# A change to a kernel

A Trainium2 kernel in Tile. Each change is traced through the code before it is run; then its result is given, and at the end why.

## The inputs

From the reference program:

~~~python
D_MODEL = 1024
BATCH = 1
SEQ = 512
DEPTH = 2
DEC_BATCH = 1
DEC_SEQ = 256
PAST_LEN = 128
HEAD_DIM = 64
A_WIDTH = D_MODEL // 2
A_HEADS = A_WIDTH // HEAD_DIM
B_WIDTH = D_MODEL - A_WIDTH
IN_AB = 3 * A_WIDTH + 3 * B_WIDTH
DILATED_BRANCHES = ((128, 1), (512, 4), (2048, 16))
CONV_WIDTH = 3
ROPE_THETA = 500000.0
ROPE_DIM = HEAD_DIM // 4
RWKV_HEAD = 64
RWKV_HEADS = D_MODEL // RWKV_HEAD
DECAY_LORA = 64
AAA_LORA = 64
GATE_LORA = 128
GN_EPS = 64e-5
N_MEM = 256
CA_HEADS = 4
CA_HEAD_DIM = D_MODEL // CA_HEADS
FF_RAW = -(-8 * D_MODEL // 3)
D_FF = -(-FF_RAW // 256) * 256
N_EVEN = (DEPTH + 1) // 2
N_ODD = DEPTH // 2
RMS_EPS = 1e-6
NEG_INF = -1e30
kernel_name = 'hybrid_dilated_conv_rwkv7_encoder'
~~~

The reference program's inputs, by name, type and shape:

~~~text
x_prompt: float32 [1, 512, 1024]
x_sample: float32 [1, 256, 1024]
mem_prompt: float32 [1, 256, 1024]
mem_sample: float32 [1, 256, 1024]
norm_mix: float32 [2, 1024]
norm_cross: float32 [2, 1024]
norm_mem: float32 [2, 1024]
norm_ffn: float32 [2, 1024]
norm_final: float32 [1024]
ab_w_in: float32 [1, 1024, 3072]
ab_w_out: float32 [1, 1024, 1024]
ab_conv: float32 [1, 3, 512]
rw_mu: float32 [1, 6, 1024]
rw_wr: float32 [1, 1024, 1024]
rw_wk: float32 [1, 1024, 1024]
rw_wv: float32 [1, 1024, 1024]
rw_wo: float32 [1, 1024, 1024]
rw_w0: float32 [1, 2, 1024]
rw_w1: float32 [1, 2, 1024, 64]
rw_w2: float32 [1, 2, 64, 1024]
rw_a0: float32 [1, 2, 1024]
rw_a1: float32 [1, 2, 1024, 64]
rw_a2: float32 [1, 2, 64, 1024]
rw_g1: float32 [1, 1024, 128]
rw_g2: float32 [1, 128, 1024]
rw_kk: float32 [1, 1024]
rw_ka: float32 [1, 1024]
rw_rk: float32 [1, 16, 64]
rw_lnx_w: float32 [1, 1024]
rw_lnx_b: float32 [1, 1024]
ca_wq: float32 [2, 1024, 1024]
ca_wkv: float32 [2, 1024, 2048]
ca_wo: float32 [2, 1024, 1024]
ffn_wgu: float32 [2, 1024, 5632]
ffn_wdown: float32 [2, 2816, 1024]
~~~

## The kernel

This version passes the check below. Parts that the changes do not touch are left out, as marked.

~~~python
import copy
import itertools
from contextlib import ExitStack, contextmanager
import concourse.bass as bass
import concourse.tile as tile
from concourse import mybir
from concourse.masks import make_identity
F32 = mybir.dt.float32
F32R = mybir.dt.float32r
I32 = mybir.dt.int32
AF = mybir.ActivationFunctionType
OP = mybir.AluOpType
AX = mybir.AxisListType
PSUM = bass.MemoryType.PSUM
D = 1024
KT = 8
SP, SS = 512, 256
T = SP + SS
SEQS = ((0, SP), (SP, T))
NMEM = 256
DFF = 2816
RMS_EPS = 1e-6
NBIG = 4
FILL = ([1.2, 1.2] + [1.05] * 3 + [1.] * 3, [.9] * 2 + [1.] * 3 + [.5, 0.])
PIECE = {256: 2, 512: 1, 768: 8}
EARLY = 8
LATE = ((8, 16), (16, 22))
LAST = ((0, 8), (8, 16), (16, 20), (20, 22))
class Net:
    def __init__(self, ctx, tc, a, xs=None):
        self.ctx, self.tc, self.nc, self.a = ctx, tc, tc.nc, a
        nc = self.nc
        pool = lambda name, bufs=1, **kw: ctx.enter_context(tc.tile_pool(name=name, bufs=bufs, **kw))
        self.cst = pool("cst")
        self.tp = pool("tp", 2)
        self.W, self.seqs = T, SEQS
        self.slots, self.wide = None, False
        self.open_x()
        self.nmm = 2
        self.open_dense()
    def big(self, name):
        pool, n = self.bigs
        tag, n = ("t", n) if self.slots else ("i", self.small) if name in ("xi", "kvr", "e", "tab") else ("t", n)
        return pool.tile([128, self.W], F32, name=name, tag=tag, bufs=n)
    def at(self, n):
        f = copy.copy(self)
        f.W, f.seqs = n, ((0, n),)
        return f
    def sm(self, *shape):
        n = 1
        for s in shape:
            n *= s
        t = self.psm.tile([128, 512], F32, name="sm" if self.psm is not self.pmm else "mm")[:, :n]
        return t if len(shape) == 1 else t.rearrange("p (a b) -> p a b", b=shape[-1])
    def open_x(self, side="right"):
        self.res = self.tc.tile_pool(name="res", bufs=1, side=side, reuse_waits="tile")
        pool = self.res.__enter__()
        self.xt = pool.tile([128, KT, T], F32, name="x")
        self.x = [self.xt[:, m, :] for m in range(KT)]
    def save_x(self, to, q):
        s0, s1 = SEQS[q]
        for m in range(KT):
            self.nc.sync.dma_start(to[q][m], self.x[m][:, s0:s1])
    def of(self, q):
        s0, s1 = SEQS[q]
        f = self.at(s1 - s0)
        f.x = [x[:, s0:s1] for x in self.x]
        return f
    def normed_of(self, q):
        s0, s1 = SEQS[q]
        xs, rstd = self.normed
        return [(h[:, s0:s1], l[:, s0:s1]) for h, l in xs], rstd[:, s0:s1]
    def close_x(self):
        self.res.__exit__(None, None, None)
        self.x = None
    def open_dense(self, small=3):
        self.dn = ExitStack()
        pool = lambda name, bufs=1, **kw: self.dn.enter_context(self.tc.tile_pool(name=name, bufs=bufs, reuse_waits="tile", **kw))
        self.wp = pool("wp", 2)
        self.xsp = pool("xsp")
        self.nrm = pool("nrm")
        self.bigs, self.small = (pool("bigs"), NBIG), small
        self.open_psum()
    def open_psum(self):
        self.pd = ExitStack()
        pool = lambda name, bufs: self.pd.enter_context(self.tc.tile_pool(name=name, bufs=bufs, space=PSUM, reuse_waits="tile"))
        self.pmm = pool("pmm", self.nmm)
        self.psm = pool("psm", 2)
    def close_dense(self):
        self.pd.close()
        self.dn.close()
    @contextmanager
    def phase(self, name="ph"):
        with self.tc.tile_pool(name=name, bufs=1, reuse_waits="tile") as p:
            old, self.ph = getattr(self, "ph", None), p
            yield p
            self.ph = old
    def consts(self):
        nc, a = self.nc, self.a
        self.ident = self.cst.tile([128, 128], F32, name="ident")
        make_identity(nc, self.ident)
        self.ones = self.cst.tile([128, 1], F32, name="ones")
        nc.vector.memset(self.ones, 1.0)
        self.mhalf = self.cst.tile([128, 16], F32, name="mhalf")
        nc.vector.memset(self.mhalf, -0.5)
        self.col = param_columns()
        n = sum(VECTORS.values())
        self.par = self.cst.tile([128, n], F32, name="par")
        nc.sync.dma_start(self.par, a["par"])
        self.mu = self.cst.tile([128, 2, 48], F32, name="mu")
        m = self.par[:, self.col["rw_mu"]:self.col["rw_mu"] + 48]
        nc.gpsimd.tensor_scalar(self.mu[:, 0], m, -1.0, 1.0, op0=OP.mult, op1=OP.add)
        nc.gpsimd.tensor_scalar(self.mu[:, 1], m, 0.5, None, op0=OP.mult)
    def p(self, name, i, m):
        c = self.col[name] + i * 8 + m
        return self.par[:, c:c + 1]
    def load_x(self, srcs):
        self.first = {}
        for h in range(0, KT, 2):
            if h in (2, 4):
                self.first[256 * (4 - h)] = next(self.wcols(self.a["ab_w_in"][0], 0, 8, 256 * (4 - h), 128))
            for src, (s0, s1) in zip(srcs, SEQS):
                self.nc.sync.dma_start(self.xt[:, h:h + 2, s0:s1], src[h * 128:(h + 2) * 128, :].rearrange("(k p) t -> p k t", p=128))
    def rsqrt(self, v, n, eps, scale):
        w = self.tp.tile([128, 16], F32, name="rs_w")
        self.nc.vector.tensor_scalar(w[:, :n], v, scale, eps, op0=OP.mult, op1=OP.add)
        return self.rsqrt_of(w, n)
    def rsqrt_of(self, w, n):
        y = self.tp.tile([128, 16], F32, name="rs_y")
        self.nc.gpsimd.tensor_tensor(y[:, :n], w[:, :n], self.mhalf[:, :n], op=OP.pow)
        return y
    def spread(self, y, n):
        nc = self.nc
        bc = self.big("bc").rearrange("p (t c) -> p t c", c=128)
        nc.vector.tensor_copy(bc[:, :n], y[:, :n].unsqueeze(2).to_broadcast([128, n, 128]))
        w = self.W if self.slots else max(self.W, SP)
        r = self.nrm.tile([128, w], F32, name="rstd" if w > SP else "rstd5", bufs=1)[:, :self.W]
        for t0 in range(0, n, 4):
            k = min(4, n - t0)
            ps = self.sm(k * 128)
            for t in range(k):
# ... lines 142 to 144 left out
    def square(self, m, x, acc=None, quick=False):
        nc = self.nc
        if m == 0:
            acc = self.nrm.tile([128, self.W], F32, name="acc", bufs=1)
            nc.scalar.activation(acc, x, AF.Square)
        else:
            sq = self.big("sq")
            nc.scalar.activation(sq, x, AF.Square)
            if quick and m == KT - 1:
                return acc, sq
            nc.gpsimd.tensor_add(acc, acc, sq)
        return acc
    def rstd(self, acc, spread=True):
        nc, n = self.nc, self.W // 128
        ps = self.sm(8)
        acc = acc if type(acc) is tuple else (acc,)
        for t in range(n):
            for i, s in enumerate(acc):
                nc.tensor.matmul(ps[:, t:t + 1], lhsT=s[:, t * 128:(t + 1) * 128], rhs=self.ones,
                                 start=i == 0, stop=i == len(acc) - 1)
        y = self.rsqrt(ps[:, :n], n, RMS_EPS, 1.0 / D)
        return self.spread(y, n) if spread else y
    def pair(self, tag="xs", bufs=16):
        if not self.slots:
            pool = self.xsp if tag == "xs" else self.ph
            return [pool.tile([128, self.W], F32R, name=tag, bufs=bufs) for _ in range(2)]
        if self.W > 256:
            return [self.slot(n)[:, :512].bitcast(F32R) for n in "ab"]
        t = self.slot("b").bitcast(F32R)
        return t[:, :256], t[:, 256:512]
    def slot(self, n):
        return self.slots.tile([128, 514], F32, name="f" + n, bufs=8)
    def split(self, src, g=None, tag="xs", bufs=16):
        nc = self.nc
        hi, lo = self.pair(tag, bufs)
        if g is None:
            nc.scalar.copy(hi, src)
            nc.vector.tensor_sub(lo, src, hi.bitcast(F32))
        else:
            nc.scalar.activation(hi, src, AF.Copy, scale=g)
            nc.vector.scalar_tensor_tensor(lo, src, g, hi.bitcast(F32), op0=OP.mult, op1=OP.subtract)
        return hi, lo
    def norm_in(self, name, l):
        out, ps = [], None
        for m in range(KT):
            out.append(self.split(self.x[m], self.p(name, l, m)))
            ps = self.square(m, self.x[m], ps)
        return out, ps
    def kept(self, key, nk):
        if key not in self.lows:
            self.lows[key] = self.lowd.tile([128, nk, 128], F32, name="low%d" % len(self.lows))
        return self.lows[key]
    def wcols(self, w, r0, nk, c0, n, keep=None):
        if self.slots:
            t = self.wtiles([([w[r0:r0 + nk * 128, j:j + 128]], nk) for j in range(c0, c0 + n, 128)])
            for j in range(c0, c0 + n, 128):
                yield t
            return
        nc = self.nc
        W = min(n, 2048 // nk // 128 * 128)
        cw = min(W, 1024 // nk // 128 * 128)
        for g0 in range(c0, c0 + n, W):
            g = min(W, c0 + n - g0)
            raw = self.wp.tile([128, nk, W], F32, name="wraw", bufs=2)
            nc.sync.dma_start(raw[:, :, :g], w[r0:r0 + nk * 128, g0:g0 + g].rearrange("(k p) c -> p k c", p=128))
            for j in range(0, g, cw):
                m = min(cw, g - j)
                hi = self.wp.tile([128, nk, cw], F32R, name="whi", bufs=2)
                lo = self.wp.tile([128, nk, cw], F32R, name="wlo", bufs=2)
                nc.scalar.copy(hi[:, :, :m], raw[:, :, j:j + m])
                nc.vector.tensor_sub(lo[:, :, :m], raw[:, :, j:j + m], hi[:, :, :m].bitcast(F32))
                for i in range(0, m, 128):
                    if keep:
                        nc.sync.dma_start(self.kept((*keep, (g0 + j + i) // 128), nk), lo[:, :, i:i + 128].bitcast(F32))
                    yield [(hi[:, k, i:i + 128], lo[:, k, i:i + 128]) for k in range(nk)]
    def wtiles(self, seq):
        nc = self.nc
        pool = self.slots or self.ph
        def load():
            for parts, nk, *scale in seq:
                for k0 in range(0, nk, 4):
                    n = min(4, nk - k0)
                    raw = (self.slot("a")[:, :512].rearrange("p (k c) -> p k c", c=128) if self.wide else
                           pool.tile([128, 4, 128], F32, name="traw", bufs=2))
                    c = 0
                    for w in parts:
                        e = c + w.shape[1]
                        nc.sync.dma_start(raw[:, :n, c:e], w[128 * k0:128 * (k0 + n), :].rearrange("(k p) c -> p k c", p=128))
                        c = e
                    lows = scale if scale and len(scale[0].shape) == 3 else ()
                    for f in () if lows else scale:
                        nc.vector.tensor_mul(raw[:, :n], raw[:, :n], f[:, k0:k0 + n].unsqueeze(2).to_broadcast([128, n, 128]))
                    hi = pool.tile([128, 4, 128], F32R, name="thi", bufs=3)
                    lo = pool.tile([128, 4, 128], F32R, name="tlo", bufs=3)
                    nc.scalar.copy(hi[:, :n], raw[:, :n])
                    if lows:
                        nc.sync.dma_start(lo[:, :n].bitcast(F32), lows[0][:, k0:k0 + n])
                    else:
                        (nc.gpsimd if self.slots else nc.vector).tensor_sub(lo[:, :n], raw[:, :n], hi[:, :n].bitcast(F32))
                    yield [(hi[:, k, :], lo[:, k, :]) for k in range(n)]
        it = load()
        cur = next(it, None)
        while cur:
            nxt = next(it, None)
            yield from cur
            cur = nxt
    def abreast(self, ws, xs):
        ps = [self.pmm.tile([128, self.W], F32, name="mm") for _ in ws]
        for k in range(KT):
            for t, w in zip(ps, ws):
                self.mm(t, w[k:k + 1], xs[k:k + 1], k == 0, k == KT - 1)
        return ps
    def mm(self, ps, w, xs, start=True, stop=True):
        for _ in self.mms(ps, w, xs, start, stop):
            pass
    def products(self, ps, pairs):
        for k, (a, b) in enumerate(pairs):
            for j, (u, v) in enumerate(((0, 0), (0, 1), (1, 0))):
                self.nc.tensor.matmul(ps, lhsT=a[u], rhs=b[v], start=k == 0 and j == 0, stop=k == len(pairs) - 1 and j == 2)
    def mms(self, ps, w, xs, start=True, stop=True):
        nc = self.nc
        n = len(xs) if type(xs) is list else KT
        for k in range(n):
            xh, xl = xs[k] if type(xs) is list else next(xs)
            wh, wl = w[k] if type(w) is list else next(w)
            for s0, s1 in self.seqs:
                nc.tensor.matmul(ps[:, s0:s1], lhsT=wh, rhs=xh[:, s0:s1], start=start and k == 0, stop=False)
                nc.tensor.matmul(ps[:, s0:s1], lhsT=wh, rhs=xl[:, s0:s1], start=False, stop=False)
                nc.tensor.matmul(ps[:, s0:s1], lhsT=wl, rhs=xh[:, s0:s1], start=False, stop=stop and k == n - 1)
            if (k + 1) % PIECE[self.W] == 0 and k + 1 < n:
                yield
    def ffn(self, l, given=None, groups=((0, 8), (8, 16), (16, 22)), keep=None, outs=None):
        nc = self.nc
        gu, dn = self.a["ffn_wgu"][l], self.a["ffn_wdown"][l]
        c = 128 * groups[0][0]
        low = ("gu",) if given else None
        pre = ahead(self.wcols(gu, 0, 8, c, 256, low), self.wcols(gu, 0, 8, DFF + c, 256, low))
        first = None
        if given:
            xs, rstd = given
        else:
            xs, acc = self.norm_in("norm_ffn", l)
            first = self.abreast([next(w) for w in pre], xs)
            rstd = self.rstd(acc)
            self.normed = xs, rstd
        for h0, h1 in groups:
            hid = []
            for j in range(h0, h1, 2):
                if j != groups[0][0]:
                    pre = [self.wcols(gu, 0, 8, j * 128, 256, low), self.wcols(gu, 0, 8, DFF + j * 128, 256, low)]
                wg, wu = pre
                for i in range(2):
                    pg, pu = first or (None, None)
                    if not first:
                        pg = self.pmm.tile([128, self.W], F32, name="mm")
                        self.mm(pg, next(wg), xs)
                    g = self.big("g")
                    nc.vector.tensor_mul(g, pg, rstd)
                    th = self.big("th")
                    nc.scalar.activation(th, g, AF.Tanh, scale=0.5)
                    if not first:
                        pu = self.pmm.tile([128, self.W], F32, name="mm")
                        self.mm(pu, next(wu), xs)
                    first = None
                    u = self.big("u")
                    nc.vector.scalar_tensor_tensor(u, pu, 0.5, rstd, op0=OP.mult, op1=OP.mult)
                    nc.vector.tensor_mul(u, u, g)
                    nc.vector.scalar_tensor_tensor(u, th, 1.0, u, op0=OP.add, op1=OP.mult)
                    if keep is None:
                        hid.append(self.split(u, tag="hid"))
                    else:
                        hid.append(self.at(SP).split(u[:, :SP], tag="hid"))
                        f = self.at(SS)
                        f.ph = self.hs
                        keep.append(f.split(u[:, SP:], tag="hs", bufs=2 * (h1 - h0)))
            if h1 == DFF // 128 and outs:
                self.ffn_end(l, hid, outs)
            else:
                (self if keep is None else self.of(0)).ffn_down(l, h0, hid, low and ("dn", h0))
    def ffn_down(self, l, h0, hid, low=None):
        n = len(hid)
        for m, w in enumerate(self.wcols(self.a["ffn_wdown"][l], h0 * 128, n, 0, D, low)):
            ps = self.pmm.tile([128, self.W], F32, name="mm")
            self.mm(ps, w, hid)
            self.nc.vector.tensor_add(self.x[m], self.x[m], ps)
    def ffn_small(self, l, x, hid, part, h):
# ... lines 331 to 333 left out
        xs, acc = self.norm_in("norm_ffn", l)
# ... lines 335 to 338 left out
        NH = DFF // 128
        ws = []
        for h0 in range(h, NH, 4):
            h1 = min(h0 + 4, NH)
            ws += [([gu[:, c:c + 128]], 8, self.lows["gu", c // 128]) for j in range(h0, h1) for c in (j * 128, DFF + j * 128)]
            g0 = max(g for g, _ in LATE if g <= h0)
            ws += [([dn[h0 * 128:h1 * 128, c:c + 128]], h1 - h0, self.lows["dn", g0, c // 128][:, h0 - g0:h1 - g0])
                   for c in range(0, D, 128)]
        ws = self.wtiles(ws)
        for h0 in range(h, NH, 4):
            h1 = min(h0 + 4, NH)
            for j in range(h0, h1):
                ps = self.pmm.tile([128, self.W], F32, name="mm")
# ... lines 352 to 359 left out
                ps = self.pmm.tile([128, self.W], F32, name="mm")
# ... lines 361 to 367 left out
            for m in range(KT):
                ps = self.pmm.tile([128, self.W], F32, name="mm")
# ... lines 370 to 389 left out
    def mem_kv(self, l):
# ... lines 391 to 393 left out
        for m in range(KT):
            t = self.slots.tile([128, 512], F32, name="traw", bufs=2) if self.slots else self.big("mst")
# ... lines 396 to 399 left out
        for m, w in enumerate(self.wcols(a["ca_wkv"][l], 0, 8, 0, 2 * D)):
            ps = self.pmm.tile([128, self.W], F32, name="mm")
# ... lines 402 to 412 left out
    def ca(self, l, kv):
        nc, a = self.nc, self.a
        KV = {}
        def load(h):
            for m in (2 * h, 2 * h + 1):
                for i, n in ((m, "K"), (KT + m, "V")):
                    t = self.at(512).big("kvr")
                    nc.sync.dma_start(t, self.kvd[l][i])
                    hl = [kv.tile([128, 512], F32R, name=n + s, bufs=2 if n == "K" else 3) for s in "hl"]
                    nc.scalar.copy(hl[0], t)
                    nc.gpsimd.tensor_sub(hl[1], t, hl[0].bitcast(F32))
                    KV[n, m] = hl
        wq, = ahead(self.wcols(a["ca_wq"][l], 0, 8, 0, D))
        xs, acc = self.norm_in("norm_cross", l)
        load(0)
        def query(h, st):
            st["q"] = []
            first = self.abreast([next(wq), next(wq)], xs) if h == 0 else None
            for i in range(2):
                if first:
                    ps = first[i]
                else:
                    ps = self.pmm.tile([128, T], F32, name="mm")
                    self.mm(ps, next(wq), xs)
                st["q"].append(self.split(ps, tag="q", bufs=6))
                yield
        def attend(h, st):
            q = st["q"]
            pT = [self.ph.tile([128, 2, T], F32R, name="pT" + s, bufs=1) for s in "hl"]
            def turn(p, t2):
                p2 = self.psm.tile([128, 2, 2, 128], F32, name="sm")
                for i in range(2):
                    for f in range(2):
                        nc.tensor.transpose(p2[:, f, i, :], p[:, i, f * 128:(f + 1) * 128], self.ident)
                hi, lo = cut(pT, slice(None), slice(t2 * 256, t2 * 256 + 256))
                p2 = p2.rearrange("p f i t -> p f (i t)")
                nc.scalar.copy(hi, p2)
                nc.vector.tensor_sub(lo, p2, hi.bitcast(F32))
            todo = None
            for t2 in range(3):
                s = t2 // 2
                ps = self.psm.tile([128, 2, NMEM], F32, name="sm")
# ... lines 455 to 458 left out
                mx = self.tp.tile([128, 2], F32, name="mx")
# ... lines 460 to 462 left out
                den = self.tp.tile([128, 2], F32, name="den")
# ... lines 464 to 476 left out
            for c in range(2):
                ps = self.pmm.tile([128, T], F32, name="mm")
                for s, (s0, s1) in enumerate(SEQS):
                    v = KV["V", 2 * h + c]
                    self.products(ps[:, s0:s1], [(cut(v, slice((2 * s + f) * 128, (2 * s + f + 1) * 128)),
                                                  cut(pT, f, slice(s0, s1))) for f in range(2)])
                st["o"].append(self.split(ps, tag="o", bufs=4))
                yield
        def out(h, st):
            for m, w in enumerate(self.wcols(a["ca_wo"][l], h * 256, 2, 0, D)):
                ps = self.pmm.tile([128, T], F32, name="mm")
                self.mm(ps, w, st["o"])
                nc.vector.tensor_add(self.x[m], self.x[m], ps)
                if m % 2:
                    yield
        st = [{} for _ in range(4)]
        weave((query(0, st[0]), 2))
        r16 = self.tp.tile([128, 8], F32, name="r16")
# ... lines 495 to 501 left out
    def mixer0_tables(self, pool):
        nc, a = self.nc, self.a
        BF, NS = mybir.dt.bfloat16, 896
        self.cnt = pool.tile([128, NS], BF, name="cnt")
        self.mask = pool.tile([128, NS], BF, name="mask")
        H = NS // 4
# ... lines 508 to 526 left out
    def mixer0(self):
        nc, a = self.nc, self.a
        w_in, w_out = a["ab_w_in"][0], a["ab_w_out"][0]
        shuf = list(range(8, 16)) + list(range(8)) + list(range(16, 32))
        xs = [self.split(x, self.p("norm_mix", 0, m)) for m, x in enumerate(self.x)]
        ps = None
        for m in range(KT):
            ps = self.square(m, self.x[m], ps, True)
        self.rot = [self.m0c.tile([128, SP], F32, name=f"rot{i}") for i in range(2)]
        for i in range(2):
            nc.sync.dma_start(self.rot[i], a["rot"][i])
        def product(col, tag="mm", **kw):
            ps = self.pmm.tile([128, T], F32, name=tag, **kw)
            self.mm(ps, next(self.wcols(w_in, 0, 8, col, 128)), xs)
            return ps
        def proj(col, scale=1.0):
            ps = early.pop(col, None) or product(col)
            z = self.big("z")
            nc.vector.scalar_tensor_tensor(z, ps, scale, rstd, op0=OP.mult, op1=OP.mult)
            return z
# ... lines 547 to 549 left out
        def rotary(z):
            r = self.big("r")
            nc.vector.stream_shuffle(r, z, shuf)
            for s0, s1 in SEQS:
                nc.vector.tensor_mul(r[:, s0:s1], r[:, s0:s1], self.rot[1][:, :s1 - s0])
                nc.gpsimd.tensor_mul(z[:, s0:s1], z[:, s0:s1], self.rot[0][:, :s1 - s0])
            nc.vector.tensor_add(z, z, r)
            return z
        def half(z, to, rest):
            for t, r, rows in zip(to, rest, heads):
                nc.scalar.copy(t[rows], z[rows])
                nc.gpsimd.tensor_sub(r[rows], z[rows], t[rows].bitcast(F32))
        def other(t, h, src):
            nc.sync.dma_start(t[heads[1 - h]].bitcast(F32), src)
        heads = [slice(0, 64), slice(64, 128)]
        def keys(p, o):
            z = rotary(proj(512 + p * 128))
            hi = [self.ph.tile([128, T], F32R, name="qk", bufs=12) for _ in heads]
            lo = [self.ph.tile([128, T], F32R, name="qk", bufs=12) for _ in heads]
            half(z, hi, lo)
            for h, rows in enumerate(heads):
                for t in (hi[h], lo[h]):
                    other(t, h, t[rows].bitcast(F32))
            o["k"] = list(zip(hi, lo))
            yield
            z = rotary(proj(p * 128, 0.125))
            o["q"] = [self.ph.tile([128, T], F32R, name="qk", bufs=12) for _ in heads]
# ... lines 577 to 580 left out
        def values(p, o):
            o["v"] = proj(1024 + p * 128)
            yield
        def turned(o):
            v = o["v"]
            V = o["V"] = [self.ph.tile([128, 6, 128], F32R, name="V" + s, bufs=1) for s in "hl"]
            for h in range(2):
                ps = self.psm.tile([128, 3, 128], F32, name="sm")
                for i in range(3):
                    nc.tensor.transpose(ps[:, i, :], v[:, (3 * h + i) * 128:(3 * h + i + 1) * 128], self.ident)
                hi, lo = cut(V, slice(3 * h, 3 * h + 3))
                nc.scalar.copy(hi, ps)
                nc.vector.tensor_sub(lo, ps, hi.bitcast(F32))
        def attend(p, o):
            q, k = o["q"], o["k"]
            py = self.pmm.tile([128, T], F32, name="py", bufs=1)
            def turn(e, pT, hs, s0, t, n):
                p2 = self.psm.tile([128, 4, 128], F32, name="sm")
                for i in range(n // 128):
                    nc.tensor.transpose(p2[:, i, :], e[:, i * 128:(i + 1) * 128], self.ident)
                hi, lo = cut(pT, slice(0, n // 128), slice(t % 2 * 128, t % 2 * 128 + 128))
                nc.scalar.copy(hi, p2[:, :n // 128])
                nc.vector.tensor_sub(lo, p2[:, :n // 128], hi.bitcast(F32))
                if t % 2:
                    c = s0 + t * 128 - 128
                    vs = slice(0, hs.stop)
                    self.products(py[vs, c:c + 256], [(cut(o["V"], s0 // 128 + i, vs), cut(pT, i)) for i in range(n // 128)])
            todo = None
            for h in (1, 0):
                hs = slice(64 * h, 64 * h + 64)
                for s0, s1 in SEQS:
                    n = s1 - s0
                    for t in range(n // 128):
                        if t % 2 == 0:
                            pT = [self.ph.tile([128, 4, 256], F32R, name="pT" + s, bufs=1) for s in "hl"]
                        off = 384 - 128 * t
                        ps = self.psm.tile([128, 512], F32, name="sm")
# ... lines 618 to 621 left out
                        mx = self.tp.tile([128, 1], F32, name="mx0")
                        nc.vector.tensor_tensor_reduce(e[:, :n], ps[:, :n], self.mask[:, off:off + n], -1.0, 3e38,
                                                       OP.add, OP.min, mx)
                        nc.scalar.activation(e[:, :n], e[:, :n], AF.Exp, bias=mx, scale=-1.0)
                        den = self.tp.tile([128, 1], F32, name="den0")
# ... lines 627 to 637 left out
        def conv(p, o):
# ... lines 639 to 643 left out
            yb = proj(1536 + p * 128)
            nc.vector.tensor_scalar_mul(h, u, self.cw(1, p))
            for s0, s1 in SEQS:
                for j, x, y in ((0, 0, 1), (2, 1, 0)):
                    to = h[:, s0 + y:s1 - x]
                    nc.vector.scalar_tensor_tensor(to, u[:, s0 + x:s1 - y], self.cw(j, p), to, op0=OP.mult, op1=OP.add)
            nc.vector.tensor_mul(h, h, yb)
            o["yb"] = self.split(h, tag="y", bufs=6)
            yield
        def out(p, o):
            wa = self.wcols(w_out, p * 128, 1, 0, D)
            wb = self.wcols(w_out, 512 + p * 128, 1, 0, D)
            for m in range(KT):
                ps = self.pmm.tile([128, T], F32, name="mm")
                self.mm(ps, next(wa), [o["ya"]], stop=False)
                self.mm(ps, next(wb), [o["yb"]], start=False)
                nc.vector.tensor_add(self.x[m], self.x[m], ps)
                if m % 2:
                    yield
        st = [{} for _ in range(4)]
        part = lambda f, p: f(p, st[p])
        two = lambda f, p: lump(part(f, p), .5)
        mem_norm, mem = self.at(512).mem_norm(), lump(self.at(512).mem_kv(0), 6)
# ... lines 667 to 672 left out
        def attends():
            for p in range(4):
                turned(st[p])
                yield from attend(p, st[p])
        weave((attends(), 52), (itertools.chain(*dense), 70), (mem_norm, 32, 12))
        weave((part(out, 3), 4))
    def cw(self, j, p):
        c = self.col["ab_conv"] + 4 * j + p
        return self.par[:, c:c + 1]
    def mixer1_tables(self, c):
        nc = self.nc
        self.tri = c.tile([128, 2, 128], F32, name="tri2")
        with self.tc.tile_pool(name="tri", bufs=1) as t:
            v = t.tile([128, 128], F32, name="cmp")
            nc.gpsimd.iota(v, pattern=[[1, 128]], base=0, channel_multiplier=-1, allow_small_or_imprecise_dtypes=True)
            tri = t.tile([128, 2, 128], F32, name="tri")
# ... lines 689 to 698 left out
        self.gmu = c.tile([128, 2, 48], F32, name="gmu")
# ... lines 700 to 702 left out
        self.blk = c.tile([128, 128], F32, name="blk")
# ... lines 704 to 706 left out
        self.id32 = c.tile([128, 32], F32, name="id32")
        for q in range(4):
            nc.vector.tensor_copy(self.id32[32 * q:32 * q + 32, :], self.ident[32 * q:32 * q + 32, 32 * q:32 * q + 32])
        self.lane = c.tile([128, 2], F32, name="lanes")
        nc.vector.tensor_reduce(self.lane[:, 0:1], self.id32[:, 0:16], axis=AX.X, op=OP.add)
        nc.vector.tensor_reduce(self.lane[:, 1:2], self.id32[:, 16:32], axis=AX.X, op=OP.add)
        self.head0 = c.tile([128, 8, 64], mybir.dt.bfloat16, name="head0")
        nc.vector.memset(self.head0, 1.0)
        nc.vector.memset(self.head0[:, :, 0:1], 0.0)
        k0 = self.col["rw_ka"]
        self.ka = c.tile([128, 2, 8], F32, name="ka2")
        nc.vector.tensor_scalar(self.ka[:, 0, :], self.par[:, k0:k0 + 8], 0.5, None, op0=OP.mult)
        nc.vector.tensor_scalar(self.ka[:, 1, :], self.par[:, k0:k0 + 8], -0.5, 1.0, op0=OP.mult, op1=OP.add)
        self.half = c.tile([128, 4, 8], F32, name="half")
# ... lines 721 to 724 left out
    def rwkv_in(self, x, save, L):
# ... lines 726 to 734 left out
        def shift(m):
            s = x[m]
            if self.slots:
                z = self.slot("a")
                z, x[m] = z[:, :n + 2], z[:, n + 2:2 * n + 2]
            else:
                z = self.ph.tile([128, n + 2], F32, name=f"xn{m}")
            xn[m] = z
            nc.gpsimd.memset(z[:, 0:1], 0.0)
            nc.gpsimd.memset(z[:, n + 1:n + 2], 0.0)
            nc.vector.scalar_tensor_tensor(z[:, 1:n + 1], s, self.p("norm_mix", 1, m), rstd, op0=OP.mult, op1=OP.mult)
            nc.gpsimd.tensor_add(x[m], z[:, 0:n], z[:, 2:n + 2])
        def mixed(i, tag="xs", bufs=16):
            for m in range(KT):
                if not xn[m]:
                    shift(m)
                t = self.big("xi")
                nc.scalar.activation(t, xn[m][:, 1:n + 1], AF.Copy, scale=self.mu[:, 0, 8 * i + m:8 * i + m + 1])
                nc.vector.scalar_tensor_tensor(t, x[m], self.mu[:, 1, 8 * i + m:8 * i + m + 1], t, op0=OP.mult, op1=OP.add)
                yield self.split(t, tag=tag, bufs=bufs)
# ... lines 755 to 763 left out
        def low(i):
            ps = self.pmm.tile([128, n], F32, name="mm")
            yield from self.mms(ps, lora, mixed(i, "xl", 8))
            t = self.big("pt")
            self.low_end(i, t, ps)
            nc.sync.dma_start(L["wag".index(LOW[i])], t)
            yield
        def full(c, i):
            wcs = self.wcols(a["rw_w" + c][0], 0, 8, 0, D, (c,))
            ps = [(self.pmm.tile([128, n], F32, name="mm"), wc) for wc in itertools.islice(wcs, 3)]
# ... lines 774 to 780 left out
            for m in range(KT):
                if m < len(ps):
                    t = ps[m][0]
                else:
                    t = self.pmm.tile([128, n], F32, name="mm")
# ... lines 786 to 793 left out
        for _ in take(fulls[0], KT + 3):
            pass
        for _ in take(lows, p):
# ... lines 797 to 800 left out
    def low_end(self, i, to, ps):
        nc = self.nc
        if LOW[i] == "a":
            nc.scalar.copy(to, ps)
        else:
            nc.scalar.activation(to, ps, AF.Tanh, scale=0.5 if LOW[i] == "g" else 1.0)
        if LOW[i] == "g":
            nc.vector.tensor_scalar(to, to, 0.5, 0.5, op0=OP.mult, op1=OP.add)
    def small_low(self, x, L, mix, rstd, nxt):
        nc, n = self.nc, PIECE[self.W]
        xs, sq = [], None
# ... lines 812 to 819 left out
        for j, i in enumerate(LOW):
# ... lines 821 to 824 left out
            ps = [self.pmm.tile([128, self.W], F32, name="mm") for _ in range(2)]
# ... lines 826 to 846 left out
    def small_in(self, mixed, nxt, save):
        nc, a, n = self.nc, self.a, PIECE[self.W]
        for j, (c, i) in enumerate(FULL):
# ... lines 850 to 855 left out
            def out(m, ps):
                z = self.big("pt")
                nc.scalar.copy(z, ps)
                nc.sync.dma_start(save[c, m], z)
            for m in cols:
                ps = self.pmm.tile([128, self.W], F32, name="mm")
# ... lines 862 to 864 left out
            pss = [self.pmm.tile([128, self.W], F32, name="mm") for _ in last]
# ... lines 866 to 877 left out
    def rwkv_out(self, z, x):
# ... lines 879 to 885 left out
        for m, w in enumerate(self.wcols(self.a["rw_wo"][0], 0, 8, 0, D)):
            ps = self.pmm.tile([128, self.W], F32, name="mm")
# ... lines 888 to 893 left out
    def rwkv_out_part(self, k0, zs, x):
        for m, w in enumerate(self.wcols(self.a["rw_wo"][0], 128 * k0, len(zs), 0, D)):
            ps = self.pmm.tile([128, self.W], F32, name="mm")
            for _ in self.mms(ps, w, zs):
                pass
            self.nc.vector.tensor_add(x[m], x[m], ps)
    def head_rsqrt(self, sq, eps, scale, clamp, big, pool):
        nc = self.nc
        ps = pool.tile([128, 4, 2], F32, name="e")
# ... lines 903 to 905 left out
        w = self.tp.tile([128, 16], F32, name="rs_w")
# ... lines 907 to 914 left out
        out = pool.tile([128, 512], F32, name="e")
# ... lines 916 to 918 left out
    def mixer1_scan(self, L, rkv, zs, bvs, fill):
        nc, a, ph = self.nc, self.a, self.ph
        KAPPA = 0.6065306597126334
        W, NC_ = 512, 8
# ... lines 923 to 927 left out
        NG = 4
        t6 = lambda name: ph.tile([128, 8 * 65], F32, name=name, tag="t", bufs=6)[:, :W]
        tt = lambda name: self.tl.tile([128, W], F32, name=name, tag="tt", bufs=3)
# ... lines 931 to 935 left out
        X_ = [ph.tile([128, 16, 64], F32, name=f"Xinv{i}") for i in range(2)]
        XL = ph.tile([128, 16, 32], F32, name="XL0")
        for X in X_:
            nc.vector.memset(X, 0.0)
        eye = ph.tile([128, 2, 16, 16], F32, name="eye")
# ... lines 941 to 943 left out
        S_ = [ph.tile([128, 2, 128], F32, name=f"S{i}") for i in range(4)]
        for S in S_:
            nc.vector.memset(S, 0.0)
        def wide(lhsT, rhs, pool):
            ps = pool.tile([128, W], F32, name="e")
            for (c, l), r in zip(lhsT, rhs):
                nc.tensor.matmul(ps[:, c], lhsT=l, rhs=r, start=True, stop=True)
            return ps
        def prep(u, o):
# ... lines 953 to 956 left out
            for n in ("k", "r", "v"):
                io[n] = ph.tile([128, W], F32, name="io" + n, bufs=1)
# ... lines 959 to 961 left out
            w2 = ph.tile([128, 2, 256], F32, name="w2r", bufs=1)
# ... lines 963 to 971 left out
            AR = []
            BK = []
            dec = ph.tile([128, 2 * NC_], F32, name="dec", bufs=3)
            o.update(AR=AR, BK=BK, dec=dec)
            ks = None
            def second(i, d):
                rows = lohi[d]
                th = t6("th")
                ps = wide([(c, w2[rows, i, 128 * j:128 * j + 128]) for j, (p, c) in enumerate(parts)],
                          [Lq[i][rows]] * np_, self.pp)
                for p, c in parts:
                    to = th[:, rc(c)][:, ::-1] if d else th[:, c]
                    nc.scalar.activation(to, ps[:, c], AF.Tanh, scale=0.5, bias=self.half[:, 2 * i + d, p:p + 1])
                return th
            for d in range(2):
# ... lines 987 to 992 left out
                E = ph.tile([128, NC_ * 65], F32, name="E", tag="t", bufs=6).rearrange("p (c t) -> p c t", c=NC_)
# ... lines 994 to 1003 left out
                bk = ph.tile([128, NC_, 2, 64], F32, name=f"bk{d}", bufs=3 - d)
                ar = ph.tile([128, NC_, 2, 64], F32, name=f"ar{d}", bufs=3 - d)
# ... lines 1006 to 1028 left out
            for p, c in parts:
                rk = ph.tile([128, 128], F32, name="rk", bufs=2)
# ... lines 1031 to 1036 left out
        def inverse(u, o):
            o["G"] = []
            AR, BK = o["AR"], o["BK"]
            o["X"] = X_[u % 2]
            st = steps[units[u][0]]
            for i in range(NG):
                gt = ph.tile([128, 2, 2, 2, 128], F32, name="G", bufs=7)
                ps = [self.pg.tile([128, 2, 2, 128], F32, name=f"g{h}") for h in range(2)]
# ... lines 1045 to 1062 left out
            xt = ph.tile([128, 16, 32], F32, name="lane", bufs=1)
            nc.vector.transpose(xt.rearrange("p m (a s) -> p m a s", a=2), XL.rearrange("p u (a m) -> p m a u", a=2))
            xr = ph.tile([128, 16, 16], F32, name="xr", bufs=1)
            nc.vector.scalar_tensor_tensor(xr, xt[:, :, 0:16], self.lane[:, 0:1], xt[:, :, 16:32], op0=OP.mult, op1=OP.add)
            yield
            t16 = ph.tile([128, 64], F32, name="lt2", bufs=1)
# ... lines 1069 to 1079 left out
            X1 = o["X1"] = ph.tile([128, 16, 32], F32, name="X1", bufs=1)
            nc.vector.transpose(X1, XL)
            yield
            G, Y = o["G"], ph.tile([128, 16, 32], F32, name="Y", bufs=1)
# ... lines 1084 to 1086 left out
            ps = self.pg.tile([128, 16, 32], F32, name="g1")
# ... lines 1088 to 1092 left out
            ps = self.pg.tile([128, 16, 32], F32, name="g0")
# ... lines 1094 to 1100 left out
        def merge(u, o):
            X1, G, Y = o["X1"], o["G"], o["Y"]
            X = o["X"]
# ... lines 1104 to 1108 left out
            ps = self.pg.tile([128, 16, 32], F32, name="g1")
# ... lines 1110 to 1118 left out
            ps = self.pg.tile([128, 16, 32], F32, name="g0")
# ... lines 1120 to 1127 left out
        def scan(u, o):
# ... lines 1129 to 1131 left out
            v2 = ph.tile([128, NC_, 2, 64], F32, name="v2", bufs=1)
# ... lines 1133 to 1139 left out
            def pour():
                todo[0] += rate[2 + u] / 24
                while todo[0] >= 1:
                    todo[0] -= 1
                    with tc.issue_after(last[0].ins):
                        next(fill, None)
            def mm(o, lhsT, rhs, start=False):
                last[0] = nc.tensor.matmul(o, lhsT=lhsT, rhs=rhs, start=start, stop=False, skip_group_check=True)
            def ahead(i):
                g = st[2 * i:2 * i + 2]
                uv = ph.tile([128, 2, 2, 128], F32, name="uv", bufs=2)
                ps = self.pe.tile([128, 2, 128], F32, name="e")
# ... lines 1152 to 1155 left out
                bt = ph.tile([128, 2, 2, 128], F32, name="BT", bufs=2)
                ps = self.pe.tile([128, 2, 2, 128], F32, name="e")
# ... lines 1158 to 1163 left out
            ybank = self.py.tile([128, W], F32, name="y")
# ... lines 1165 to 1167 left out
            for i in range(NG):
                uv, bt = nxt
                for j in range(2):
# ... lines 1171 to 1173 left out
                    C = self.pc.tile([128, 384], F32, name="C")
                    P, U, Z = C[:, 0:128], C[:, 128:256], C[:, 256:384].rearrange("p (d v) -> p d v", d=2)
# ... lines 1176 to 1182 left out
                    R = ph.tile([128, 128], F32, name="R", bufs=2)
# ... lines 1184 to 1210 left out
                    if after:
                        state[ch] = S1
                        if after > 1:
                            left[ch] = ph.tile([128, 2, 64], F32, name="Sd", bufs=2)
# ... lines 1215 to 1223 left out
        def tail(u, o):
# ... lines 1225 to 1228 left out
            g2 = self.tl.tile([128, 256], F32, name="g2", bufs=1)[:, :128 * len(parts)]
# ... lines 1230 to 1248 left out
        NU = len(units)
# ... lines 1250 to 1257 left out
        for _ in fill:
            pass
        z = []
        for n in "krv":
            t = ph.tile([128, W], F32, name="io" + n, bufs=1)
# ... lines 1263 to 1266 left out
    def fill_len(self):
        n, m = -(-8 // PIECE[256]), -(-8 // PIECE[512])
        h = DFF // 128 - EARLY
        return (6 + 27 * n + 2 * h * n + 8 * sum(-(-min(4, h - i) // PIECE[256]) for i in range(0, h, 4)),
                4 + 16 * m + 1 + 8 * m)
# ... lines 1272 to 1285 left out
        yield from f.rwkv_out([zs[0][m] for m in range(KT)], xsave[0])
    def mixer1(self, l=1):
        tc, nc = self.tc, self.nc
        with tc.tile_pool(name="spill", bufs=1, space=bass.MemoryType.DRAM) as dram:
            dt = lambda n, w: dram.tile([128, w], F32, name=n)
# ... lines 1291 to 1310 left out
            with tc.tile_pool(name="lora", bufs=1, side="right") as lora, \
                    tc.tile_pool(name="fill", bufs=1, side="right", reuse_waits="tile") as f.slots:
# ... lines 1313 to 1315 left out
                with tc.tile_pool(name="tail", bufs=1, side="right", reuse_waits="tile") as self.tl, self.phase(), ExitStack() as c:
                    L = [[lora.tile([128, s1 - s0], F32, name=f"l{q}{n}") for n in "wag"] for q, (s0, s1) in enumerate(SEQS)]
                    for d, t in zip(Ld, L[0]):
                        nc.sync.dma_start(t, d)
                    pool = lambda name, bufs: c.enter_context(tc.tile_pool(name=name, bufs=bufs, space=PSUM, reuse_waits="tile"))
# ... lines 1321 to 1333 left out
    def ffn_end(self, l, hid, outs):
        nc = self.nc
        ws = list(self.wcols(self.a["ffn_wdown"][l], DFF - 128 * len(hid), len(hid), 0, D))
        for q, (s0, s1) in enumerate(SEQS):
# ... lines 1338 to 1340 left out
            for m in range(KT):
                ps = f.pmm.tile([128, f.W], F32, name="mm")
# ... lines 1343 to 1350 left out
def cut(p, *i):
    return [t[(slice(None), *i)] for t in p]
def ahead(*gens):
    return [itertools.chain([next(g)], g) for g in gens]
def lump(g, n):
    while True:
        for _ in range(max(1, int(n))):
            if next(g, True) is not None:
                return
        for _ in range(max(1, int(1 / n))):
            yield
def take(g, n):
    for _ in range(n):
        if next(g, True) is not None:
            return
        yield
def weave(*parts):
    parts = [[s[0] if s else 0, n, g] for g, n, *s in parts]
    while parts:
        q = min(parts, key=lambda q: q[0] / q[1])
        q[0] += 1
        if next(q[2], True) is not None:
            parts.remove(q)
def go(n, xs, ys):
    dram = n.ctx.enter_context(n.tc.tile_pool(name="kvd", bufs=1, space=bass.MemoryType.DRAM))
    n.memn = [dram.tile([128, 512], F32, name=f"memn{m}") for m in range(KT)]
    n.kvd = [[dram.tile([128, 512], F32, name=f"kvd{l}{m}") for m in range(2 * KT)] for l in range(2)]
    n.xpart = [dram.tile([128, SS], F32, name=f"xpart{m}") for m in range(KT)]
    n.xsave = [[dram.tile([128, s1 - s0], F32, name=f"xsave{q}{m}") for m in range(KT)] for q, (s0, s1) in enumerate(SEQS)]
# ... lines 1380 to 1382 left out
    def cross(l):
        with n.tc.tile_pool(name="kv", bufs=1) as kvp:
            with n.phase():
                n.ca(l, kvp)
    with n.tc.tile_pool(name="m0c", bufs=1) as n.m0c, n.phase():
# ... lines 1388 to 1392 left out
    n.hsp = n.tc.tile_pool(name="hs", bufs=1, reuse_waits="tile")
# ... lines 1394 to 1404 left out
def shape_constants():
    import numpy as np
    inv = (np.float32(500000.0) ** (np.float32(-2.0) * np.arange(8, dtype=np.float32) / np.float32(16))).astype(np.float32)
    ang = inv[:, None] * np.arange(SP, dtype=np.float32)[None, :]
    rot = np.zeros((2, 128, SP), np.float32)
    rot[0] = 1.0
    for h in (0, 64):
        rot[0, h:h + 8] = rot[0, h + 8:h + 16] = np.cos(ang)
        rot[1, h:h + 8] = -np.sin(ang)
        rot[1, h + 8:h + 16] = np.sin(ang)
    return {"rot": rot}
LOW = {5: "g", 1: "w", 4: "a"}
FULL = (("v", 3), ("k", 2), ("r", 0))
VECTORS = dict(norm_mix=16, norm_cross=16, norm_mem=16, norm_ffn=16, norm_final=8, rw_mu=48, rw_w0=16, rw_a0=16,
               rw_kk=8, rw_ka=8, rw_rk=8, rw_lnx_w=8, rw_lnx_b=8, ab_conv=12)
def param_columns():
    out, n = {}, 0
    for k, r in VECTORS.items():
        out[k] = n
        n += r
    return out
def lay_out(inputs):
    import numpy as np
    v = {k: np.asarray(x) for k, x in inputs.items()}
    out = {k: x for k, x in v.items() if k not in VECTORS and k[:2] not in ("x_", "me")}
    out["mem"] = np.concatenate([v[k][0].T for k in ("mem_prompt", "mem_sample")], axis=1)
    out.update({k: x[0].T for k, x in v.items() if k[:2] == "x_"})
    out["par"] = np.concatenate([v[k].reshape(-1, 128) for k in VECTORS], axis=0).T
    out.update(shape_constants())
    return {k: np.ascontiguousarray(x) for k, x in out.items()}
def kernel(**inputs):
# ... lines 1436 to 1440 left out
    for name, v in lay_out(inputs).items():
        arrays[f"in_{name}_dram"] = v
        a[name] = nc.dram_tensor(f"in_{name}_dram", v.shape, mybir.dt.from_np(v.dtype), kind="ExternalInput").ap()
    ys = [nc.dram_tensor(f"out_{i}_dram", (D, n), F32, kind="ExternalOutput").ap() for i, n in enumerate((SP, SS))]
# ... lines 1445 to 1449 left out
~~~

## The check

Each version is built for the chip and then run in the instruction-level simulator with its race detector on. The run must end, and the outputs must be finite and agree with the reference within bounds. A version can fail by a data race, a semaphore race, a deadlock, NaN or inf, wrong values, a read of memory that it has not written, or a refusal by the build. The simulator fills memory that was never written with NaN and refuses most reads of bytes that still belong to an earlier tile. Tile gives a tile its slot at its first write; tiles of one tag take their slots in the order in which the code first writes them, while other ready work may be reordered; a deadlock over slots is found when the kernel is built. The race detector takes semaphore waits and drains, with what follows from them, as order. Queue order serves between TensorE's matmuls and transposes, except in the row-tile case below; on another engine it does not order a compute instruction's write after an earlier compute instruction's read, whatever the distance. It also counts as data races, when nothing orders them, two engines on one PSUM bank and 32-partition quadrant, reads included; two matmuls from different row tiles of one tiling mode into one bank and quadrant; and two Pool instructions in which different Q7 cores both read or both write the same 16 partitions, the cores being counted from each operand's start partition. A wait on an engine's compute instruction covers its earlier compute instructions. Most reads of SBUF or PSUM bytes last written under another tensor's name are refused, padding included.

## Change 1, to the kernel above

~~~diff
--- before.py
+++ after.py
@@ -201,22 +201,28 @@
                 yield t
             return
         nc = self.nc
-        W = min(n, 2048 // nk // 128 * 128)
-        cw = min(W, 1024 // nk // 128 * 128)
+        W = min(n, 2048 // nk // 128 * 128 if nk > 1 else 512)
+        cw = min(W, 1024 // max(2, nk) // 128 * 128)
         for g0 in range(c0, c0 + n, W):
             g = min(W, c0 + n - g0)
             raw = self.wp.tile([128, nk, W], F32, name="wraw", bufs=2)
             nc.sync.dma_start(raw[:, :, :g], w[r0:r0 + nk * 128, g0:g0 + g].rearrange("(k p) c -> p k c", p=128))
             for j in range(0, g, cw):
                 m = min(cw, g - j)
-                hi = self.wp.tile([128, nk, cw], F32R, name="whi", bufs=2)
-                lo = self.wp.tile([128, nk, cw], F32R, name="wlo", bufs=2)
-                nc.scalar.copy(hi[:, :, :m], raw[:, :, j:j + m])
-                nc.vector.tensor_sub(lo[:, :, :m], raw[:, :, j:j + m], hi[:, :, :m].bitcast(F32))
+                parts = []
+                for k0 in range(0, nk, -(-nk // 2)):
+                    k1 = min(nk, k0 - (-nk // 2))
+                    hi = self.wp.tile([128, k1 - k0, cw], F32R, name="whi", bufs=4)
+                    lo = self.wp.tile([128, k1 - k0, cw], F32R, name="wlo", bufs=4)
+                    nc.scalar.copy(hi[:, :, :m], raw[:, k0:k1, j:j + m])
+                    nc.vector.tensor_sub(lo[:, :, :m], raw[:, k0:k1, j:j + m], hi[:, :, :m].bitcast(F32))
+                    parts.append((k0, k1, hi, lo))
                 for i in range(0, m, 128):
                     if keep:
-                        nc.sync.dma_start(self.kept((*keep, (g0 + j + i) // 128), nk), lo[:, :, i:i + 128].bitcast(F32))
-                    yield [(hi[:, k, i:i + 128], lo[:, k, i:i + 128]) for k in range(nk)]
+                        low = self.kept((*keep, (g0 + j + i) // 128), nk)
+                        for k0, k1, _, lo in parts:
+                            nc.sync.dma_start(low[:, k0:k1], lo[:, :, i:i + 128].bitcast(F32))
+                    yield [(hi[:, k, i:i + 128], lo[:, k, i:i + 128]) for k0, k1, hi, lo in parts for k in range(k1 - k0)]
     def wtiles(self, seq):
         nc = self.nc
         pool = self.slots or self.ph
@@ -535,9 +541,22 @@
         self.rot = [self.m0c.tile([128, SP], F32, name=f"rot{i}") for i in range(2)]
         for i in range(2):
             nc.sync.dma_start(self.rot[i], a["rot"][i])
+        head = lambda p: [2048 + 128 * p, 2560 + 128 * p, 1536 + 128 * p]
+        keyq = lambda p: [512 + 128 * p, 128 * p]
+        cols = [1024, *head(0), *keyq(1), 1152, *head(1), *keyq(2), None, *head(2), 1280, *keyq(3), *head(3), None, 1408]
+        made = {}
+        def make():
+            c = cols.pop(0) if cols else None
+            if c is not None:
+                made[c] = next(self.wcols(w_in, 0, 8, c, 128))
+        make()
         def product(col, tag="mm", **kw):
             ps = self.pmm.tile([128, T], F32, name=tag, **kw)
-            self.mm(ps, next(self.wcols(w_in, 0, 8, col, 128)), xs)
+            if col not in made:
+                make()
+            w = made.pop(col)
+            make()
+            self.mm(ps, w, xs)
             return ps
         def proj(col, scale=1.0):
             ps = early.pop(col, None) or product(col)
~~~

### Trace

1. The diff in order.
   - `wcols`: at nk = 1, `W` is capped at 512. `cw` becomes `min(W, 1024 // max(2, nk) // 128 * 128)`.
   - `wcols`: each `whi`/`wlo` pair is split along k into two tiles, and bufs go from 2 to 4. Copy and subtract run per half.
   - `wcols`: the `keep` DMA becomes one per half into `low[:, k0:k1]`. The yielded list joins the halves.
   - `mixer0`: a list `cols`, a dict `made` and a function `make` fetch the next 128-column weight one product early. `None` entries skip a fetch. `product` takes its weight from `made`.

2. Split arithmetic. `-(-nk // 2)` is the rounded-up half, and `k0 - (-nk // 2)` parses as k0 + ceil(nk/2).
   - nk = 8: k ranges 0:4 and 4:8, cw = 128, each tile [128,4,128].
   - nk = 6: 0:3 and 3:6, cw = 128.
   - nk = 4: 0:2 and 2:4, cw = 256.
   - nk = 2: 0:1 and 1:2, cw = 512.
   - nk = 1: the single range 0:1, cw = 512.
   
   The comprehension yields parts in k order with local k, so entry 5 of nk = 8 is local 1 of the second tile, which holds raw k = 5. The indices are right, and every byte a matmul reads is written by the copy or subtract with the same `:m`.

3. Space. The largest `whi` is now 512 floats, 2048 bytes, times 4 = 8192. Before it was 1024 floats, 4096 bytes, times 2 = 8192. `wlo` is the same. `wraw` keeps its nk = 8, W = 256 maximum. Nothing grows.

4. Operand legality. ScalarE copies F32 SBUF into F32R, and VectorE subtracts two SBUF inputs starting at partition 0, so both lie in one quadrant. For nk > 1 the only shape change is a shorter middle dimension; at nk = 1 the last one goes from 1024 to 512.

5. `keep`. Is a low part left unwritten? `low` is [128, nk, 128]; the DMAs fill 0:4 and 4:8 for nk = 8, 0:3 and 3:6 for (16, 22). The inner `lo` rebinds no name needed later, since `parts` holds the tuples. `wtiles` reads the same tile by slices, so the tracked dependency covers both writers. Each lo slot is released only after its DMA. Closed.

6. Slots outside mixer0. Does splitting create a hold that exceeds four? In `ffn`, `pre` primes wg and wu at nk = 8: 2 + 2 = 4 slots, formerly 1 + 1 = 2 of 2. In `ca`, `abreast([next(wq), next(wq)], xs)` also uses 4. `out` in ca, nk = 2, has groups of 512 columns with two slots each. `ffn_end` lists all of `ffn_down`'s columns; with `LAST` ending (20, 22), if that is the grouping in use, nk = 2 gives two groups, 4 slots, formerly 2 of 2. For even nk the demand is the old one doubled against doubled bufs, and halves can free earlier.
   `islice(wcs, 3)` in `full` takes three groups; the third needs the first group's halves. Those are read by the matmuls into the first `ps`, which do not need the third group, and the capacity in whole groups is unchanged. The lines between are left out.

7. nk = 1 in mixer0's `out`. At m = 0, `next(wa)` takes one slot and `next(wb)` one. They serve m = 0..3; at m = 4 each generator takes another. In total four single slots, so four bufs hold the whole call. `raw` takes 2 slots per half, and each is released after its copy and subtract. Matmuls at m = 7 read columns 384:512 of the second tiles. In range.

8. `load_x` and the first `make()`. `self.first` holds columns 512 and 0: 2 + 2 = 4 slots, all occupied. `make()` for 1024 is traced before the lines that consume `first` (partly left out, around `early`). Does its copy wait on something behind itself? Its slots belong to `first`. The matmuls on that need `xs`, traced before `make()`, and PSUM tiles whose first writes come before product(1024). Neither needs the 1024 weight. The scheduler may take that ready PE work while the copy waits, so there is no cycle. The ScalarE copies feeding `xs` come earlier in code, hence are not behind the blocked copy.

9. Steady fetch. product(1024): in `made`, popped, `make()` fetches 2048, then the matmuls run. Live: 2 slots current, 2 next. At product(2048): popped, `make()` for 2560 takes the slots of 1024, whose matmuls are traced already. A middle trip: product(256), the last of `keyq(2)`, pops and `make()` meets `None`; nothing is held. product(2304) is not in `made`, so `make()` fetches it, then pops and fetches 2816. Last: product(1920) meets `None`; 1408 is fetched on demand, and the following `make()` sees an empty list.

10. Columns. heads 2048/2560/1536 by p match `yb = proj(1536 + p * 128)`, and keys call 512 + 128p then 128p, as `keyq` has it; values use 1024, 1152, 1280, 1408. Columns 512 and 0 are absent because `first` serves them. A call order other than `cols` could raise a KeyError at build. The order in `dense`, and conv's first two products, are left out.

11. Held weight across other users. Suppose `made` keeps 2 slots while `out(p)` runs: wa and wb take the other two, and at m = 4 the next wa would wait on the held weight, whose product comes later in PSUM tag order. That would deadlock. `mem_kv` does likewise with two whole groups. The `None` entries leave nothing held at two points, before head(2) and before 1408; after 1408 nothing is held either. Those are three gaps, as many as the calls out(0), out(1), out(2) that must precede the printed `weave((part(out, 3), 4))`. Old `out` held both slots for all eight m, so no other `wcols` user could run inside it. Which calls sit in the gaps is left out; no printed line places one elsewhere.

12. Races. Slot reuse is ordered by the release of all accessors, across ScalarE, VectorE, TensorE and DMA. No PSUM tile, row tile or Pool instruction is altered: `product` still issues the same `mm` on the same `ps`. Splitting the copies leaves matmul order and values identical.

13. Weighing. The riskiest new access is the prefetched weight held through `made`; step 9 shows one weight ahead fits four slots exactly, and the `None` gaps of step 11 leave room for `out`. Step 8's early fetch has no cycle. What remains is the hidden `dense` order, which could bring a build deadlock or a KeyError. The forecast is that the version passes.

Verdict before the run: it passes the check (chance of passing: 80 in 100).

### Result

The version passed the check. It also gave the right result on a Trainium2 chip.

## Why change 1 passed

A near version deadlocked:

~~~text
DeadlockException: Deadlock detected!
Tile wraw_3802 (needed by I-3803, InstDMACopy from kernel.py::209) is waiting for a slot of tag 'wraw' (without tag= or offset=, a tile's tag is its name) of pool 'wp' (bufs=2); all of that tag's slots are held by wraw_3748, wraw_3790.
Tile mm_3829 (needed by I-3830, InstMatmult from kernel.py::277) is waiting for a slot of tag 'mm' (without tag= or offset=, a tile's tag is its name) of pool 'pmm' (bufs=2); all of that tag's slots are held by mm_3789, mm_3815.
If the tiles on a line above must be live at the same time, raise bufs= for their tag or give some of them another tag.
[cut]
~~~

From that version to this one:

~~~diff
--- before.py
+++ after.py
@@ -202,5 +202,5 @@
             return
         nc = self.nc
-        W = min(n, 2048 // nk // 128 * 128)
+        W = min(n, 2048 // nk // 128 * 128 if nk > 1 else 512)
         cw = min(W, 1024 // max(2, nk) // 128 * 128)
         for g0 in range(c0, c0 + n, W):
@@ -544,13 +544,15 @@
         head = lambda p: [2048 + 128 * p, 2560 + 128 * p, 1536 + 128 * p]
         keyq = lambda p: [512 + 128 * p, 128 * p]
-        cols = [1024, *head(0), *keyq(1), 1152, *head(1), *keyq(2), *head(2), 1280, *keyq(3), *head(3), 1408]
+        cols = [1024, *head(0), *keyq(1), 1152, *head(1), *keyq(2), None, *head(2), 1280, *keyq(3), *head(3), None, 1408]
         made = {}
         def make():
-            if cols:
-                c = cols.pop(0)
+            c = cols.pop(0) if cols else None
+            if c is not None:
                 made[c] = next(self.wcols(w_in, 0, 8, c, 128))
         make()
         def product(col, tag="mm", **kw):
             ps = self.pmm.tile([128, T], F32, name=tag, **kw)
+            if col not in made:
+                make()
             w = made.pop(col)
             make()
~~~

The tight place is `wraw` with `bufs=2`. A raw tile is free only once every column group in it has been copied. At nk = 1 the near version's `W` is 1024 but `cw` is 512, so each raw in mixer0's `out` waits for two copies.

Counting ids from the code, `mm_3789` is the `ps` at m = 0, `wraw_3790` is wa's raw, and after one copy, one subtract and six matmuls `wraw_3802` is wb's raw. `mm_3815` and `mm_3829` fit m = 1 and 2. `wraw_3748` is likely a 256-column raw of `mem_kv`, whose second 128 columns are still to be copied.

Both holders then need a `whi` tile that the code writes after wb's first one. Tiles of one tag are first written in code order, as the checker states, so wb's raw waits on copies that must follow it: a cycle. The waiting `mm_3829` follows from it: `mm_3789` and `mm_3815` still lack wb's matmuls.

`2048 // nk // 128 * 128 if nk > 1 else 512` makes W equal cw. One copy and one subtract release wa's raw, and wb takes that slot while the other raw stays held. The kernel before the change had W = cw = 1024, which gave the same protection.

The near version also lacks the `None` gaps; the printed part of the message does not show whether they were needed too.

The trace in hindsight. The forecast was right, but the deciding risk was reached only in part. Step 7 has the key fact, that each raw "is released after its copy and subtract", but it does not count a third, half-copied raw against the two `wraw` slots. Steps 11 and 13 place the risk in `whi` and the `None` gaps instead.

Step 11 is false in "at m = 4 the next wa would wait on the held weight": the held weight has 2 of 4 slots, wa and wb have 1 each, and wa's own slot frees after its m = 3 matmuls. So "That would deadlock" does not follow from `out` alone. Nor does "`mem_kv` does likewise with two whole groups" by itself: its printed loop takes one group of two slots at a time, which fits beside the held weight, and a group's slots free after its last matmul.

The order in `dense`, used in steps 10 and 11, rested on left-out lines; the pass settles that it gives neither a KeyError nor a slot cycle.

To carry over. When a loaded tile is cut into smaller groups that a generator copies lazily, check that half-copied tiles do not hold every slot of their tag when another user of it comes before their last copies; here, compare `W` with `cw` for each nk and count the raws still half copied.
